# A change to a kernel

A Trainium2 kernel in Tile for eight cores. Each change is traced through the code before it is run; then its result is given, and at the end why.

## The inputs

From the reference program:

~~~python
D_MODEL = 1024
BATCH = 1
SEQ = 512
DEPTH = 2
RMS_EPS = 1e-5
SSD_EXPAND = 2
SSD_INNER = SSD_EXPAND * D_MODEL
SSD_HEAD_DIM = 64
SSD_HEADS = SSD_INNER // SSD_HEAD_DIM
SSD_STATE = 128
SSD_GROUPS = 4
SSD_HPG = SSD_HEADS // SSD_GROUPS
SSD_CONV = 4
SSD_CHUNK = 128
SSD_CONV_CH = SSD_INNER + 2 * SSD_GROUPS * SSD_STATE
ATTN_HEAD_DIM = 128
ATTN_KV_HEADS = D_MODEL // ATTN_HEAD_DIM
ATTN_PATTERNS = ((128, 1), (512, 4), (2048, 16))
ATTN_N_PAT = len(ATTN_PATTERNS)
ATTN_Q_HEADS = ATTN_N_PAT * ATTN_KV_HEADS
ATTN_OUT = ATTN_KV_HEADS * ATTN_HEAD_DIM
ATTN_BLOCK = 128
ROPE_THETA = 500000.0
ROPE_DIM = ATTN_HEAD_DIM // 4
FFN_HIDDEN = -(-8 * D_MODEL // (3 * 256)) * 256
_SEGMENTS = (SSD_INNER, SSD_CONV_CH, SSD_HEADS, ATTN_Q_HEADS * ATTN_HEAD_DIM,
             ATTN_OUT, ATTN_OUT, D_MODEL, D_MODEL)
IN_SPLITS = tuple(int(s) for s in np.cumsum(_SEGMENTS)[:-1])
N_IN = int(sum(_SEGMENTS))
kernel_name = "hybrid_ssd_dilated_attn_gated_block"
def setup_float32(seed: int = 0) -> dict:
    key = jax.random.key(0)
    ks = jax.random.split(key, 16)
    f32 = jnp.float32
    def dense(k, shape, fan_in):
        return jax.random.normal(k, shape, f32) * fan_in ** -0.5
    def gain(k, shape):
        return 1.0 + 0.02 * jax.random.normal(k, shape, f32)
    dt0 = jnp.exp(jax.random.uniform(ks[5], (DEPTH, SSD_HEADS), f32, math.log(1e-3), math.log(1e-1)))
    return {
        "x": jax.random.normal(ks[0], (BATCH, SEQ, D_MODEL), f32),
        "norm_mix": gain(ks[1], (DEPTH, D_MODEL)),
        "w_in": dense(ks[2], (DEPTH, D_MODEL, N_IN), D_MODEL),
        "conv_w": dense(ks[3], (DEPTH, SSD_CONV, SSD_CONV_CH), SSD_CONV),
        "conv_b": 0.02 * jax.random.normal(ks[4], (DEPTH, SSD_CONV_CH), f32),
        "dt_bias": dt0 + jnp.log(-jnp.expm1(-dt0)),
        "a_log": jnp.log(jax.random.uniform(ks[6], (DEPTH, SSD_HEADS), f32, 1.0, 16.0)),
        "d_skip": gain(ks[7], (DEPTH, SSD_HEADS)),
        "ssd_norm": gain(ks[8], (DEPTH, SSD_INNER)),
        "w_ssd_branch": dense(ks[9], (DEPTH, SSD_INNER, D_MODEL), SSD_INNER),
        "w_attn_branch": dense(ks[10], (DEPTH, ATTN_OUT, D_MODEL), ATTN_OUT),
        "w_out": dense(ks[11], (DEPTH, D_MODEL, D_MODEL), D_MODEL),
        "norm_ffn": gain(ks[12], (DEPTH, D_MODEL)),
        "w_gate_up": dense(ks[13], (DEPTH, D_MODEL, 2 * FFN_HIDDEN), D_MODEL),
        "w_down": dense(ks[14], (DEPTH, FFN_HIDDEN, D_MODEL), FFN_HIDDEN),
        "norm_final": gain(ks[15], (D_MODEL,)),
    }
def setup_float32(seed=0):
    import zlib
    import numpy as np
    out = dict(_drawn_inputs(seed))
    spreads = {}
    factors = {'d_skip': 6.041, 'ssd_norm': 3.761, 'norm_ffn': 2.96, 'norm_final': 2.858}
    for name, (base, spread) in spreads.items():
        noise = np.random.default_rng([zlib.crc32(name.encode()), seed]).standard_normal(out[name].shape)
        drawn = base * np.exp(spread * noise) if base else spread * noise
        out[name] = __import__('jax').numpy.asarray(drawn.astype(out[name].dtype))
    for name, factor in factors.items():
        out[name] = (out[name] * factor).astype(out[name].dtype)
    return out
def setup_inputs():
    return {k: jnp.asarray(v).astype(jnp.bfloat16) for k, v in setup_float32(0).items()}
~~~

## The kernel

This version passes the check below.

~~~python
import ml_dtypes
import numpy as np
import concourse.bass as bass
from concourse import mybir
A = mybir.AluOpType
F = mybir.ActivationFunctionType
X = mybir.AxisListType.X
BF = mybir.dt.bfloat16
F32 = mybir.dt.float32
I32 = mybir.dt.int32
D = 1024
S = 512
L = 2
T = 256
NH = S // T
EPS = 1e-5
FF = 2816
FC = FF // 8
FT = (128, 128, 96)
NEG = -1e30
ALL = (("core_a", "core_b", "hbm"),)
C8 = ("core_a", "core_b", "hbm")
def input_shard_spec():
    return {
        "dt_bias": (None, C8),
        "a_log": (None, C8),
        "d_skip": (None, C8),
        "ssd_norm": (None, C8),
        "w_ssd_branch": (None, None, C8),
        "w_attn_branch": (None, None, C8),
        "w_out": (None, None, C8),
        "norm_ffn": (None, C8),
        "w_down": (None, None, C8),
        "norm_final": (C8,),
    }
def _tables():
    i = np.arange(128)
    ident = np.eye(128, dtype=np.float32)
    upper = (i[:, None] <= i[None, :]).astype(np.float32)
    rot = np.zeros((128, 128), np.float32)
    for d in range(16):
        rot[d + 16, d] = 1.0
        rot[d, d + 16] = 1.0
    q = i[:, None]
    k = i[None, :]
    def bias(ok):
        return np.where(ok, 0.0, NEG).astype(np.float32)
    m1 = np.concatenate([bias(k >= q), bias(k <= q)], axis=1)
    def dil(n):
        same = (q - k) % n == 0
        return np.concatenate([bias(same)] * 3 + [bias(same & (k <= q))], axis=1)
    ones = np.ones((128, T), np.float32)
    bf = ml_dtypes.bfloat16
    cb = np.concatenate([ident, upper, rot, ones], axis=1).astype(bf)
    cm = np.concatenate([m1, dil(4), dil(16)], axis=1).astype(bf)
    cf = np.concatenate([ident, upper, np.ones((128, 128), np.float32)], axis=1)
    inv = 500000.0 ** (-np.arange(0, 32, 2, dtype=np.float32) / 32)
    ang = np.arange(S, dtype=np.float32)[:, None] * inv[None, :].astype(np.float32)
    cos, sin = np.cos(ang).T, np.sin(ang).T
    rope = np.stack([np.concatenate([cos, cos]), np.concatenate([-sin, sin])], axis=1)
    sel = np.zeros((8, 8), np.float32)
    for r in range(8):
        sel[r, r - r % 2] = sel[r, r - r % 2 + 1] = 1.0
    return cb, cm, cf, rope.astype(bf), sel
def kernel(tc, ins, outs):
    from contextlib import ExitStack
    with ExitStack() as es:
        es.enter_context(tc.nc.allow_low_precision(reason="bf16 activations"))
        _body(es, tc, ins, outs)
def _body(es, tc, ins, outs):
    nc = tc.nc
    V, SC, G, PE = nc.vector, nc.scalar, nc.gpsimd, nc.tensor
    GRP = [list(range(8))]
    pid = nc.partition_id()
    grp = pid // 2
    cp = es.enter_context(tc.sbuf_pool(name="const", bufs=1))
    wp = es.enter_context(tc.sbuf_pool(name="weights", bufs=2))
    lp = es.enter_context(tc.sbuf_pool(name="layer", bufs=2))
    ap = es.enter_context(tc.sbuf_pool(name="act", bufs=2))
    sp = es.enter_context(tc.sbuf_pool(name="small", bufs=4))
    pmm = es.enter_context(tc.psum_pool(name="pmm", bufs=3))
    pat = es.enter_context(tc.psum_pool(name="pat", bufs=1))
    pms = es.enter_context(tc.psum_pool(name="pms", bufs=2))
    cb_np, cm_np, cf_np, rope_np, sel_np = _tables()
    ready, last = {}, {}
    dma = [0.0]
    now = [0.0]
    live = {}
    SLOTS = {"mm": 3, "ms": 2, "sc": 1}
    busy = dict.fromkeys(("PE", "V", "SC", "G"), 0.0)
    def key(ap):
        return ap.tensor.name, ap.offset, tuple(ap.shape)
    def when(ap):
        k = key(ap)
        return ready.get(k, last.get(k[0], 0.0))
    def wrote(ap, t):
        k = key(ap)
        ready[k] = t
        last[k[0]] = max(last.get(k[0], 0.0), t)
    def is_ap(v):
        return hasattr(v, "tensor") and hasattr(v, "free_size")
    def elems(ap):
        n = 1
        for d in ap.shape[1:]:
            n *= d
        return n
    def dma_est(dst, run, t0=None):
        n = 1
        for d in dst.shape:
            n *= d
        begin = max(dma[0], now[0] + 1.5 if t0 is None else t0)
        dma[0] = begin + n * 2 / 360e3 * (2 if run < 256 else 1)
        k = dst.tensor.name
        last[k] = max(last.get(k, 0.0), dma[0] + 0.5)
    xr = ins["x"][0].rearrange("(t p) d -> p t d", p=128)
    xts = [ap.tile([128, 2, D], BF, name=f"xt{i}", tag=f"ya{i}", bufs=1) for i in range(2)]
    def load_x(t):
        dst = xts[t // 2][:, t % 2, :]
        dma_est(dst, 1024)
        nc.sync.dma_start(out=dst, in_=xr[:, t, :])
    warm = cp.tile([1, 1], F32, name="warm")
    V.memset(warm[:], 0.0)
    SC.activation(warm[:], warm[:], F.Exp)
    load_x(0)
    load_x(1)
    rown = ap.tile([8, 128], BF, name="rown", bufs=1)
    nc.scalar.dma_start(rown[:], ins["norm_mix"][0].rearrange("(a c) -> a c", c=128))
    cb = cp.tile([128, cb_np.shape[1]], BF, name="cb")
    nc.scalar.dma_start(cb[:], nc.inline_tensor(cb_np, name="cb_t")[:])
    ident, upper, rot = cb[:, 0:128], cb[:, 128:256], cb[:, 256:384]
    last[cb[:].tensor.name] = last[rown[:].tensor.name] = 4.2
    ones = cb[:, 384 : 384 + T]
    rows = ap.tile([10, 1024], BF, name="rows", tag="pr0", bufs=1)
    V.memset(rows[:], 0.0)
    cwv = ins["conv_w"][:, :, :].rearrange("l j n -> (l j) n")
    for q, (off, c) in enumerate(((pid * 256, 256), (grp * 128 + 2048, 128), (grp * 128 + 2560, 128))):
        o_ = (0, 256, 384)[q]
        nc.gpsimd.dma_start(rows[0:8, o_ : o_ + c], cwv[:, bass.ds(off, c)])
        nc.gpsimd.dma_start(rows[8:10, o_ : o_ + c], ins["conv_b"][:, bass.ds(off, c)])
    heads = cp.tile([128, 3, L, 4], F32, name="heads")
    for n, nm in enumerate(("dt_bias", "a_log", "d_skip")):
        nc.gpsimd.dma_start(
            heads[:, n, :, :],
            ins[nm][:, :].flatten().unsqueeze(0).to_broadcast([128, 8]).rearrange("p (l h) -> p l h", l=L),
        )
    nc.gpsimd.dma_start(rows[0:2, 512:768], ins["ssd_norm"][:, :])
    nc.gpsimd.dma_start(rows[0:2, 768:896], ins["norm_ffn"][:, :])
    nc.gpsimd.dma_start(rows[0:1, 896:1024], ins["norm_mix"][1:2, bass.ds(pid * 128, 128)])
    nc.gpsimd.dma_start(rows[1:2, 896:1024], ins["norm_final"][:].unsqueeze(0))
    rope = cp.tile([32, 2, S], BF, name="rope")
    sel = cp.tile([128, 8], F32, name="sel")
    nc.gpsimd.dma_start(
        out=sel[:], in_=nc.inline_tensor(sel_np, name="sel_t")[bass.ds(pid, 1), :].to_broadcast([128, 8])
    )
    last[rows[:].tensor.name] = last[sel[:].tensor.name] = 20.0
    last[heads[:].tensor.name] = 6.0
    cf = cp.tile([128, cf_np.shape[1]], F32, name="cf")
    cm = cp.tile([128, cm_np.shape[1]], BF, name="cm")
    xo = cp.tile([128, 4, 128], BF, name="xo")
    m1, m2, m3 = cm[:, 0:256], cm[:, 256:768], cm[:, 768:1280]
    identf, upperf, onesf = cf[:, 0:128], cf[:, 128:256], cf[:, 256:384]
    w_in = [ins["w_in"][l].rearrange("(k p) n -> p k n", p=128) for l in range(L)]
    W = [{}, {}]
    queue = []
    marks = {None}
    def use(l, name):
        while any(q[2] == (l, name) for q in queue):
            queue.pop(0)[1](None)
        return W[l][name]
    def start(l, name, shape, bufs, pieces, need=None):
        for n, (sl, src) in enumerate(pieces):
            def go(after, n=n, sl=sl, src=src):
                if n == 0:
                    W[l][name] = wp.tile(shape, BF, name="w_" + name, bufs=bufs)
                dst = sl(W[l][name])
                if after is not None:
                    V.tensor_copy(dst[(slice(0, 1),) + (0,) * (len(dst.shape) - 2) + (slice(0, 1),)], after)
                    busy["V"] += 0.07
                dma_est(dst, dst.shape[-1])
                nc.sync.dma_start(out=dst, in_=src)
            if l == 0:
                go(None)
            else:
                queue.append((need, go, (l, name)))
    def pump(after, n=1):
        for _ in range(n):
            if queue and queue[0][0] in marks:
                queue.pop(0)[1](after)
    def load_in(l, name, segs):
        pieces, o = [], 0
        for off, c in segs:
            pieces.append((lambda t, o=o, c=c: t[:, :, o : o + c], w_in[l][:, :, bass.ds(off, c)]))
            o += c
        start(l, name, [128, 8, o], 1, pieces, ("proj", 0, 1))
    def load_weights(l):
        load_in(l, "x", [(pid * 256 + 2048, 256)])
        load_in(l, "bc", [(grp * 128 + 4096, 128), (grp * 128 + 4608, 128)])
        load_in(l, "vdt", [(pid * 128 + 9248, 128), (pid * 4 + 5120, 4)])
        if l == 0:
            dma_est(cf[:], 384)
            nc.sync.dma_start(cf[:], nc.inline_tensor(cf_np, name="cf_t")[:])
            dma_est(rope[:], 512)
            nc.sync.dma_start(rope[:], nc.inline_tensor(rope_np, name="rope_t")[:])
        load_in(
            l, "qk",
            [(pid * 128 + 5152, 128), (pid * 128 + 6176, 128), (pid * 128 + 7200, 128), (pid * 128 + 8224, 128)],
        )
        if l == 0:
            dma_est(cm[:], 1280)
            nc.sync.dma_start(cm[:], nc.inline_tensor(cm_np, name="cm_t")[:])
            load_x(2)
            load_x(3)
        load_in(l, "z", [(pid * 256, 256)])
        load_in(l, "g", [(pid * 128 + 10272, 128), (pid * 128 + 11296, 128)])
        if l == 0:
            dma_est(xo[:], 128)
            nc.sync.dma_start(out=xo[:], in_=xr[:, :, bass.ds(pid * 128, 128)])
        for nm, key in (("att", "w_attn_branch"), ("o", "w_out")):
            src = ins[key][l].rearrange("(k p) n -> p k n", p=128)
            start(l, nm, [128, 8, 128], 2, [(lambda t: t[:], src)])
        src = ins["w_ssd_branch"][l].rearrange("(k p) n -> p k n", p=128)
        start(
            l, "ssd", [128, 16, 128], 2,
            [(lambda t, k=k: t[:, k : k + 8, :], src[:, k : k + 8, :]) for k in (0, 8)],
        )
        wgu = ins["w_gate_up"][l].rearrange("(k p) n -> p k n", p=128)
        start(
            l, "gu", [128, 8, 2, FC], 1,
            [(lambda t, g=g: t[:, :, g, :], wgu[:, :, bass.ds(pid * FC + g * FF, FC)]) for g in range(2)],
            ("ffn", 0, 1),
        )
        wd = ins["w_down"][l].rearrange("(r f) n -> f r n", r=8)
        start(
            l, "dn", [128, 8, 3, 128], 1,
            [
                (lambda t, i=i, c=c: t[:c, :, i, :], wd[i * 128 : i * 128 + c, :, :])
                for i, c in enumerate(FT)
            ],
            ("down", 0, 1),
        )
    load_weights(0)
    load_weights(1)
    par = cp.tile([128, 8, 10], F32, name="par")
    parn = cp.tile([128, 8], F32, name="parn")
    pn0 = pms.tile([128, 8], BF, name="ms")
    PE.transpose(pn0[:], rown[:], ident[:8, :8])
    V.tensor_copy(parn[:], pn0[:])
    def pc(i, r):
        return par[:, i, r : r + 1]
    def col(key, n=0):
        if key == "nm0":
            return parn[:, n : n + 1]
        if key == "nm":
            return pc(7, 0)
        if key == "fin":
            return pc(7, 1)
        return pc(4 + n, key[1]) if key[0] == "sn" else pc(6, key[1])
    half = cp.tile([128, 4, 10], F32, name="half")
    aneg = cp.tile([128, L, 4], F32, name="aneg")
    def do(eng, meth, *a, **k):
        aps = [v for v in list(a) + list(k.values()) if is_ap(v)]
        n = max(elems(v) for v in aps)
        wide = any(v.dtype == F32 and elems(v) > 16 for v in aps)
        ptr = sum(1 for v in aps[1:] if elems(v) == 1)
        if eng is PE:
            n = elems(a[0])
            f32 = any(v.dtype == F32 for v in aps[1:])
            name, cost, lat = "PE", n * 0.00051 * (4 if f32 else 1) + 0.002, 0.2
        elif eng is V:
            f = 1.04 if wide or meth in ("scalar_tensor_tensor", "tensor_reduce") else 0.55
            if meth == "tensor_scalar" and ptr:
                f = max(f, 0.75)
            name, cost, lat = "V", 0.068 + n * f * 0.001, 0.13
        elif eng is SC:
            name, cost, lat = "SC", 0.05 + n * 0.00084 + (0.093 if ptr else 0), 0.2
        else:
            name, cost, lat = "G", 0.07 + n * 0.002, 0.2
        outs_ = [a[0]] + ([k["accum_out"]] if "accum_out" in k else [])
        yield "op", name, max((when(v) for v in aps), default=0.0)
        t = now[0] + cost
        busy[name] = t
        for v in outs_:
            wrote(v, t + lat)
        r_ = getattr(eng, meth)(*a, **k)
        print('EST', getattr(r_,'ins',r_).name, name, round(now[0],3), round(cost,3), meth, a[0].tensor.name)
    def spare(tag):
        return sorted(live.setdefault(tag, [0.0] * SLOTS[tag]))
    def psum(pool, shape, dt, tag):
        yield "slot", tag
        free = spare(tag)
        t0 = free.pop(0)
        live[tag] = free
        t = pool.tile(shape, dt, name=tag)
        last[t[:].tensor.name] = t0
        return t
    def free(tag):
        live[tag].append(now[0] + 0.5)
    def allgather(dst, src, pat_, hf):
        yield "op", "G", when(src)
        n = 1
        for d in dst.shape:
            n *= d
        start = max(now[0] + 0.9, dma[0])
        end = start + n * 2 / 360e3
        dma[0] = end
        busy["G"] = now[0] + 0.15
        wrote(dst, end + 0.8)
        print('EST', 'AG', 'DMA', round(now[0],3), round(end+0.8-now[0],3), 'ag', dst.tensor.name)
        with tc.collective(replica_groups=GRP, shared_outs=[dst], sems=1, stream=hf) as cc:
            inc = cc.remote_dma_broadcast_einops(dst, src, remote_sem=cc.sems[0], repeat=pat_)
            cc.wait_inc(cc.sems[0], inc, acquire=[dst])
    def tmp(shape, dt, name, hf, bufs=1):
        return ap.tile(shape, dt, name=name, tag=f"{name}{hf}", bufs=bufs)
    def tiny(shape, name, hf, dt=F32):
        return sp.tile(shape, dt, name=name, tag=f"{name}{hf}", bufs=2)
    def params():
        prow = yield from psum(pmm, [128, 8, 16], BF, "mm")
        for i in range(8):
            yield from do(PE, "transpose", prow[:, i, 0:10], rows[:, i * 128 : (i + 1) * 128], ident[:10, :10])
        yield from do(V, "tensor_copy", par[:], prow[:, :, 0:10])
        free("mm")
        yield from do(V, "tensor_scalar", half[:], par[:, 0:4, :], 0.5, None, A.mult)
        yield from do(SC, "activation", aneg[:], heads[:, 1, :, :], F.Exp)
        yield from do(V, "tensor_scalar", aneg[:], aneg[:], -1.0, None, A.mult)
    def rsqrt(v, w, hf):
        y = tiny([128, w], "rs_y", hf)
        yield from do(V, "tensor_scalar", y[:].bitcast(I32), v.bitcast(I32), -0.5, float(0x5F3759DF), A.mult, A.add)
        for _ in range(2):
            t = tiny([128, w], "rs_t", hf)
            yield from do(V, "tensor_tensor", t[:], y[:], y[:], A.mult)
            yield from do(V, "scalar_tensor_tensor", t[:], t[:], -0.5, v, A.mult, A.mult)
            y2 = tiny([128, w], "rs_y", hf)
            yield from do(V, "scalar_tensor_tensor", y2[:], t[:], 1.5, y[:], A.add, A.mult)
            y = y2
        return y
    hT = cp.tile([128, S], F32, name="hT")
    U = {}
    LS = {}
    def own_x():
        po = yield from psum(pms, [128, S], BF, "ms")
        for b in range(4):
            yield from do(PE, "transpose", po[:, b * 128 : (b + 1) * 128], xo[:, b, :], ident)
        yield from do(V, "tensor_copy", hT[:], po[:])
        free("ms")
    def first_u(hf):
        u = tmp([128, 8, T], BF, "g8", hf, 3)
        ss = tiny([128, 2], "ss0", hf)
        junk = ap.tile([128, D], BF, name="junk", tag="pr1", bufs=1)
        for b in range(2):
            yield from do(SC, "activation", junk[:], xts[hf][:, b, :], F.Square, accum_out=ss[:, b : b + 1])
        yield from do(V, "tensor_scalar", ss[:], ss[:], 1.0 / D, EPS, A.mult, A.add)
        r = yield from rsqrt(ss[:], 2, hf)
        xn = tmp([128, 2, D], BF, "g8", hf, 3)
        for b in range(2):
            yield from do(V, "tensor_scalar", xn[:, b, :], xts[hf][:, b, :], r[:, b : b + 1], None, A.mult)
        for k in range(0, 8, 2):
            p = yield from psum(pmm, [128, 2, T], BF, "mm")
            for kk in range(2):
                for b in range(2):
                    yield from do(PE, "transpose",
                        p[:, kk, b * 128 : (b + 1) * 128], xn[:, b, (k + kk) * 128 : (k + kk + 1) * 128], ident
                    )
            yield from do(V, "tensor_scalar", u[:, k, :], p[:, 0, :], col("nm0", k), None, A.mult)
            yield from do(SC, "mul", u[:, k + 1, :], p[:, 1, :], col("nm0", k + 1))
            free("mm")
        U[0, hf] = (u, None)
    def layer_state(l):
        raw = lp.tile([128, 4, S + 3], BF, name="raw")
        qk = lp.tile([128, 4, S], BF, name="qk")
        vt = lp.tile([128, 4, 128], BF, name="vt")
        st = lp.tile([128, 256], F32, name="st")
        dg = lp.tile([128, 4, 5, 128], BF, name="dg")
        LS[l] = dict(raw=raw, qk=qk, vt=vt, st=st, dg=dg)
        yield from do(V, "memset", raw[:, :, 0:3], 0.0)
    def diags(l):
        dg = LS[l]["dg"]
        for i in range(4):
            for j in range(5):
                r = 8 + l if j == 4 else 4 * l + j
                yield from do(V, "tensor_scalar", dg[:, i, j, :], ident, half[:, i, r : r + 1], None, A.mult)
    def in_proj(l, hf, o):
        t0 = hf * T
        u, row = U[l, hf]
        if row is not None:
            rr = yield from row(BF)
            for k in range(8):
                yield from do(V, "tensor_tensor", u[:, k, :], u[:, k, :], rr[:], A.mult)
        me = (l, hf)
        def mm2(wt, c0, c1):
            p = yield from psum(pmm, [128, 2, T], F32, "mm")
            for i, c in enumerate((c0, c1)):
                for k in range(8):
                    yield from do(PE, "matmul", p[:, i, :], wt[:, k, c : c + 128], u[:, k, :], start=(k == 0), stop=(k == 7))
            return p
        xc = tmp([128, 4, T], BF, "xc", hf)
        o["xc"] = xc
        def conv(n, p):
            ls = LS[l]
            raw, dg = ls["raw"], ls["dg"]
            yield from do(SC, "copy", raw[:, 2 * n : 2 * n + 2, 3 + t0 : 3 + t0 + T], p[:])
            free("mm")
            yield "need", ("lstate", l)
            p = yield from psum(pmm, [128, 2, T], F32, "mm")
            for i in range(2):
                for j in range(4):
                    yield from do(PE, "matmul",
                        p[:, i, :], dg[:, 2 * n + i, j, :], raw[:, 2 * n + i, t0 + j : t0 + j + T],
                        start=(j == 0), stop=False,
                    )
                yield from do(PE, "matmul", p[:, i, :], dg[:, 2 * n + i, 4, :], ones, start=False, stop=True)
            th = tmp([128, 2, T], BF, f"th{n}", hf)
            yield from do(SC, "activation", th[:], p[:], F.Tanh)
            yield from do(V, "scalar_tensor_tensor", xc[:, 2 * n : 2 * n + 2, :], th[:], 1.0, p[:], A.add, A.mult)
            free("mm")
        def steps(pv):
            dtr = tiny([128, 2, 4], "dtr", hf)
            yield from do(V, "tensor_tensor",
                dtr[:], pv[:, :, 128:132], heads[:, 0, l, :].unsqueeze(1).to_broadcast([128, 2, 4]), A.add
            )
            yield from do(SC, "copy", LS[l]["vt"][:, 2 * hf : 2 * hf + 2, :], pv[:, :, 0:128])
            free("mm")
            f8 = [tiny([128, 8], f"sp{i}", hf) for i in range(5)]
            xv = dtr[:].rearrange("p b h -> p (b h)")
            yield from do(V, "scalar_tensor_tensor", f8[0][:], xv, -1.0, xv, A.mult, A.min)
            yield from do(SC, "activation", f8[1][:], f8[0][:], F.Exp)
            yield from do(V, "tensor_scalar", f8[2][:], f8[1][:], 2.0, None, A.add)
            yield from do(V, "reciprocal", f8[2][:], f8[2][:])
            yield from do(V, "tensor_tensor", f8[1][:], f8[1][:], f8[2][:], A.mult)
            yield from do(V, "tensor_tensor", f8[2][:], f8[1][:], f8[1][:], A.mult)
            yield from do(V, "tensor_scalar", f8[3][:], f8[2][:], 1.0 / 13, None, A.mult)
            for c in (11, 9, 7, 5, 3):
                yield from do(V, "scalar_tensor_tensor", f8[3][:], f8[3][:], 1.0 / c, f8[2][:], A.add, A.mult)
            yield from do(V, "scalar_tensor_tensor", f8[3][:], f8[3][:], 1.0, f8[1][:], A.add, A.mult)
            yield from do(V, "tensor_scalar", f8[4][:], xv, 0.0, None, A.max)
            dt = tiny([128, 2, 4], "dt", hf)
            yield from do(V, "scalar_tensor_tensor", dt[:].rearrange("p b h -> p (b h)"), f8[3][:], 2.0, f8[4][:], A.mult, A.add)
            adt = tiny([128, 2, 4], "adt", hf)
            yield from do(V, "tensor_tensor", adt[:], dt[:], aneg[:, l, :].unsqueeze(1).to_broadcast([128, 2, 4]), A.mult)
            ahl = tiny([128, 2, 2, 4], "ahl", hf, BF)
            yield from do(V, "tensor_copy", ahl[:, 0, :, :], adt[:])
            yield from do(V, "tensor_tensor", ahl[:, 1, :, :], adt[:], ahl[:, 0, :, :], A.subtract)
            o.update(dt=dt, adt=adt, ahl=ahl)
        def rotary(n, p):
            qk = LS[l]["qk"][:, 2 * n : 2 * n + 2, t0 : t0 + T]
            if n == 0:
                yield from do(SC, "copy", qk, p[:])
            else:
                yield from do(SC, "copy", qk[:, 0, :], p[:, 0, :])
                yield from do(SC, "mul", qk[:, 1, :], p[:, 1, :], 128.0**-0.5)
            free("mm")
            p = yield from psum(pmm, [128, 2, T], F32, "mm")
            for i in range(2):
                yield from do(PE, "matmul", p[:, i, :], rot, qk[:, i, :], start=True, stop=True)
            rt = tmp([32, 2, T], BF, "rt", hf)
            yield from do(V, "tensor_tensor",
                qk[0:32, :, :], qk[0:32, :, :],
                rope[:, 0, t0 : t0 + T].unsqueeze(1).to_broadcast([32, 2, T]), A.mult,
            )
            yield from do(V, "tensor_tensor",
                rt[:], p[0:32, :, :], rope[:, 1, t0 : t0 + T].unsqueeze(1).to_broadcast([32, 2, T]), A.mult
            )
            free("mm")
            yield from do(V, "tensor_tensor", qk[0:32, :, :], qk[0:32, :, :], rt[:], A.add)
        def gate_z(pz):
            th = tmp([128, 2, T], BF, "th0", hf)
            yield from do(SC, "activation", th[:], pz[:], F.Tanh, scale=0.5)
            zs = tmp([128, 2, T], BF, "zs", hf)
            yield from do(V, "scalar_tensor_tensor", zs[:], th[:], 1.0, pz[:], A.add, A.mult)
            free("mm")
            o["zs"] = zs
        def gates(p):
            gt = tmp([128, 2, T], BF, "gt", hf)
            yield from do(SC, "activation", gt[:], p[:], F.Tanh, scale=0.5)
            free("mm")
            o["gt"] = gt
        for n, nm in enumerate(("x", "bc")):
            p = yield from mm2(use(l, nm), 0, 128)
            yield "spawn", conv(n, p), ("conv", n, me), 0
        pv = yield from psum(pmm, [128, 2, 132], F32, "mm")
        for b in range(2):
            for k in range(8):
                yield from do(PE, "matmul",
                    pv[:, b, :], u[:, k, b * 128 : (b + 1) * 128], use(l, "vdt")[:, k, :], start=(k == 0), stop=(k == 7)
                )
        yield "spawn", steps(pv), ("dt", me), 0
        for n in range(2):
            p = yield from mm2(use(l, "qk"), 256 * n, 256 * n + 128)
            yield "spawn", rotary(n, p), ("rot", n, me), 1
        pz = yield from psum(pmm, [128, 2, T], F32, "mm")
        for b in range(2):
            for k in range(8):
                yield from do(PE, "matmul", pz[:, b, :], u[:, k, b * 128 : (b + 1) * 128], use(l, "z")[:, k, :], start=(k == 0), stop=(k == 7))
        yield "spawn", gate_z(pz), ("z", me), 0
        p = yield from mm2(use(l, "g"), 0, 128)
        yield "spawn", gates(p), ("g", me), 1
        yield "mark", ("proj", l, hf)
    def ssd(l, hf, o):
        me = (l, hf)
        yield "need", ("conv", 0, me)
        yield "need", ("conv", 1, me)
        ls, xc = LS[l], o["xc"]
        ss = tiny([128, 2], "ssg", hf)
        ys = []
        def bch(t):
            return t.unsqueeze(2).to_broadcast([128, 4, 64])
        for b in range(2):
            c = 2 * hf + b
            tk = slice(b * 128, (b + 1) * 128)
            pt = yield from psum(pms, [128, 3, 128], BF, "ms")
            for i in range(3):
                yield from do(PE, "transpose", pt[:, i, :], xc[:, i, tk], ident)
            xs = tmp([128, 3, 128], BF, "xs", hf)
            yield from do(SC, "copy", xs[:], pt[:])
            free("ms")
            xs4 = xs[:, 0:2, :].rearrange("p a c -> p (a c)").rearrange("p (h c) -> p h c", h=4)
            pc = yield from psum(pms, [128, 128], F32, "ms")
            yield from do(PE, "matmul", pc[:], xc[:, 2, tk], xc[:, 3, tk], start=True, stop=True)
            cbm = tmp([128, 128], BF, "cbm", hf)
            yield from do(V, "tensor_tensor", cbm[:], pc[:], upper, A.mult)
            free("ms")
            pump(cbm[0:1, 0:1])
            xd = tmp([128, 4, 64], BF, "xd", hf)
            yield from do(V, "tensor_tensor", xd[:], xs4, bch(heads[:, 2, l, :]), A.mult)
            yield "need", ("dt", me)
            dt, adt, ahl = o["dt"], o["adt"], o["ahl"]
            pa = yield from psum(pms, [128, 2, 4], F32, "ms")
            yield from do(PE, "matmul", pa[:, 0, :], upperf, adt[:, b, :], start=True, stop=True)
            yield from do(PE, "matmul", pa[:, 1, :], onesf, adt[:, b, :], start=True, stop=True)
            pb = yield from psum(pms, [128, 4, 128], F32, "ms")
            for h in range(4):
                for n in range(2):
                    yield from do(PE, "matmul",
                        pb[:, h, :], ahl[:, n, b, h : h + 1].to_broadcast([128, 128]), upper,
                        start=(n == 0), stop=(n == 1),
                    )
            ac = tiny([128, 3, 4], "ac", hf)
            yield from do(V, "tensor_copy", ac[:, 0:2, :], pa[:])
            free("ms")
            yield from do(V, "tensor_tensor", ac[:, 2, :], ac[:, 1, :], ac[:, 0, :], A.subtract)
            dm = tmp([128, 4, 128], F32, "dm", hf)
            for h in range(4):
                if h < 2:
                    yield from do(V, "tensor_scalar", dm[:, h, :], pb[:, h, :], ac[:, 0, h : h + 1], 0.0, A.subtract, A.min)
                else:
                    yield from do(SC, "activation", dm[:, h, :], pb[:, h, :], F.Relu, bias=ac[:, 0, h : h + 1], scale=-1.0)
            free("ms")
            ld = tmp([128, 4, 128], BF, "ld", hf)
            yield from do(SC, "activation", ld[:, 0:2, :], dm[:, 0:2, :], F.Exp)
            yield from do(SC, "activation", ld[:, 2:4, :], dm[:, 2:4, :], F.Exp, scale=-1.0)
            ea = tiny([128, 3, 4], "ea", hf)
            yield from do(SC, "activation", ea[:], ac[:], F.Exp)
            xdt = tmp([128, 4, 64], BF, "xdt", hf)
            yield from do(V, "tensor_tensor", xdt[:], xs4, bch(dt[:, b, :]), A.mult)
            m = tmp([128, 4, 128], BF, "m", hf)
            yield from do(V, "tensor_tensor", m[:], ld[:], cbm[:].unsqueeze(1).to_broadcast([128, 4, 128]), A.mult)
            py = yield from psum(pms, [128, 4, 64], F32, "ms")
            for h in range(4):
                yield from do(PE, "matmul", py[:, h, :], m[:, h, :], xdt[:, h, :], start=True, stop=True)
            if c < 3:
                xde = tmp([128, 4, 64], BF, "xde", hf)
                yield from do(V, "tensor_tensor", xde[:], xdt[:], bch(ea[:, 2, :]), A.mult)
            y = tmp([128, 4, 64], BF, "y", hf)
            yield from do(V, "tensor_tensor", y[:], xd[:], py[:], A.add)
            free("ms")
            st = ls["st"]
            if c > 0:
                yield "need", ("state", l, c - 1)
                pof = yield from psum(pms, [128, 4, 64], F32, "ms")
                yield from do(PE, "matmul", pof[:].rearrange("p h c -> p (h c)"), xc[:, 3, tk], ls["stb"][:], start=True, stop=True)
                yo = tmp([128, 4, 64], BF, "yo", hf)
                yield from do(V, "tensor_tensor", yo[:], pof[:], bch(ea[:, 0, :]), A.mult)
                free("ms")
                yield from do(V, "tensor_tensor", y[:], y[:], yo[:], A.add)
            if c < 3:
                pst = yield from psum(pms, [128, 256], F32, "ms")
                yield from do(PE, "matmul", pst[:], xs[:, 2, :], xde[:].rearrange("p h c -> p (h c)"), start=True, stop=True)
                stb = ap.tile([128, 256], BF, name="stb")
                if c == 0:
                    yield from do(V, "tensor_copy", st[:], pst[:])
                else:
                    s4 = st[:].rearrange("p (h c) -> p h c", h=4)
                    yield from do(V, "tensor_tensor", s4, s4, bch(ea[:, 1, :]), A.mult)
                    yield from do(V, "tensor_tensor", st[:], st[:], pst[:], A.add)
                free("ms")
                yield from do(SC, "copy", stb[:], st[:])
                ls["stb"] = stb
                yield "mark", ("state", l, c)
            yield "need", ("z", me)
            yz = tmp([128, 256], BF, "yz", hf, 2)
            yield from do(V, "tensor_tensor", yz[:], y[:].rearrange("p h c -> p (h c)"), o["zs"][:, b, :], A.mult)
            jk = tmp([128, 256], BF, "jk", hf)
            yield from do(SC, "activation", jk[:], yz[:], F.Square, scale=512.0**-0.5, accum_out=ss[:, b : b + 1])
            ys.append(yz)
        sg = tiny([128, 8, 2], "sg", hf)
        yield from allgather(sg[:], ss[:], "R p b -> S p R b", f"s{hf}")
        sm = tiny([128, 2, 8], "sm", hf)
        yield from do(V, "scalar_tensor_tensor",
            sm[:], sg[:].rearrange("p r b -> p b r"), 2 * EPS,
            sel[:].unsqueeze(1).to_broadcast([128, 2, 8]), A.add, A.mult,
        )
        tot = tiny([128, 2], "tot", hf)
        yield from do(V, "reduce_sum", tot[:], sm[:], axis=X)
        r = yield from rsqrt(tot[:], 2, hf)
        yn = tmp([128, 2, 256], BF, "yn", hf)
        for b in range(2):
            yield from do(V, "tensor_scalar", yn[:, b, :], ys[b][:], r[:, b : b + 1], None, A.mult)
        pt = yield from psum(pms, [128, 2, T], BF, "ms")
        for b in range(2):
            for a in range(2):
                yield from do(PE, "transpose", pt[:, a, b * 128 : (b + 1) * 128], yn[:, b, a * 128 : (a + 1) * 128], ident)
        yt = tmp([128, 2, T], BF, "yt", hf)
        yield from do(SC, "mul", yt[:, 0, :], pt[:, 0, :], col(("sn", l), 0))
        yield from do(V, "tensor_scalar", yt[:, 1, :], pt[:, 1, :], col(("sn", l), 1), None, A.mult)
        free("ms")
        ya = tmp([128, 8, 2, T], BF, "ya", hf)
        yield from allgather(ya[:], yt[:], "R p a t -> S p R a t", f"s{hf}")
        o["ya"] = ya
    def attention(l, hf, o):
        yield "need", ("dt", (l, hf))
        for h in range(hf + 1):
            yield "need", ("rot", 0, (l, h))
            yield "need", ("rot", 1, (l, h))
        ls = LS[l]
        at = tmp([128, T], BF, "at", hf)
        for b in range(2):
            j = 2 * hf + b
            n = (j + 1) * 128
            n1 = min(2, j + 1) * 128
            tq = slice(j * 128, (j + 1) * 128)
            sc = yield from psum(pat, [128, 1536], F32, "sc")
            base = 128 if j == 2 else (256 if j == 3 else 0)
            offs = {}
            pos = base
            order = (1, 2, 0) if j == 2 else (0, 1, 2)
            for g in order:
                nb = (n1 if g == 0 else n) // 128
                for i in range(nb):
                    kb = j + 1 - nb + i
                    offs[g, kb] = pos
                    pos += 128
            runs = []
            for g in order:
                for kb in sorted(k for (gg, k) in offs if gg == g):
                    o_ = offs[g, kb]
                    if runs and runs[-1][0] == g and o_ % 512 != 0:
                        runs[-1][3] += 1
                    else:
                        runs.append([g, kb, o_, 1])
            mk = (m1, m2, m3)
            for g, kb, o_, cnt in runs:
                w_ = cnt * 128
                dst = sc[:, o_ : o_ + w_]
                mo = (2 if g == 0 else 4) * 128 - (j + 1 - kb) * 128
                yield from do(PE, "matmul", dst, ls["qk"][:, g, tq], ls["qk"][:, 3, kb * 128 : kb * 128 + w_], start=True, stop=False)
                yield from do(PE, "matmul", dst, ident, mk[g][:, mo : mo + w_], start=False, stop=True)
            nm = tiny([128, 1], "nm", hf)
            yield from do(V, "tensor_reduce", nm[:], sc[:, base:pos], X, A.max, negate=True)
            pump(nm[0:1, 0:1])
            pr = ap.tile([128, 1536], BF, name="pr", tag=f"pr{hf}", bufs=1)
            rs = tiny([128, 1], "rs", hf)
            yield from do(SC, "activation", pr[:, base:pos], sc[:, base:pos], F.Exp, bias=nm[:], scale=1.0, accum_out=rs[:])
            free("sc")
            ri = tiny([128, 1], "ri", hf)
            yield from do(V, "reciprocal", ri[:], rs[:])
            dgn = tmp([128, 128], BF, "dgn", hf)
            yield from do(V, "tensor_scalar", dgn[:], ident, ri[:], None, A.mult)
            ptp = yield from psum(pms, [128, 4, 128], F32, "ms")
            for kb in range(j + 1):
                gs = [g for g in range(3) if (g, kb) in offs]
                for i, g in enumerate(gs):
                    yield from do(PE, "matmul",
                        ptp[:, kb, :], pr[:, offs[g, kb] : offs[g, kb] + 128], dgn[:],
                        start=(i == 0), stop=(i == len(gs) - 1),
                    )
            pT = tmp([128, 4, 128], BF, "pT", hf)
            yield from do(SC, "copy", pT[:, : j + 1, :], ptp[:, : j + 1, :])
            free("ms")
            po_ = yield from psum(pms, [128, 128], F32, "ms")
            for kb in range(j + 1):
                yield from do(PE, "matmul", po_[:], ls["vt"][:, kb, :], pT[:, kb, :], start=(kb == 0), stop=(kb == j))
            yield from do(SC, "copy", at[:, b * 128 : (b + 1) * 128], po_[:])
            free("ms")
        aa = tmp([128, 8, T], BF, "g8", hf, 3)
        yield from allgather(aa[:], at[:], "R p t -> S p R t", f"a{hf}")
        o["aa"] = aa
    def merge(l, hf, o):
        ya, aa = o["ya"], o["aa"]
        yield "until", when(aa[:])
        p = yield from psum(pmm, [128, 2, T], F32, "mm")
        for r in range(8):
            yield from do(PE, "matmul", p[:, 1, :], use(l, "att")[:, r, :], aa[:, r, :], start=(r == 0), stop=(r == 7))
        for r in range(16):
            yield from do(PE, "matmul", p[:, 0, :], use(l, "ssd")[:, r, :], ya[:, r // 2, r % 2, :], start=(r == 0), stop=(r == 15))
        mt = tmp([128, 2, T], BF, "ld", hf)
        yield from do(V, "scalar_tensor_tensor", mt[:], o["gt"][:], 1.0, p[:], A.add, A.mult)
        free("mm")
        pump(mt[0:1, 0, 0:1])
        mg = tmp([128, T], BF, "yo", hf)
        yield from do(V, "tensor_tensor", mg[:], mt[:, 0, :], mt[:, 1, :], A.add)
        ma = tmp([128, 8, T], BF, "g8", hf, 3)
        yield from allgather(ma[:], mg[:], "R p t -> S p R t", f"s{hf}")
        o["ma"] = ma
    def stats(hf, res):
        ht = hT[:, hf * T : (hf + 1) * T]
        sq = tmp([128, T], BF, "y", hf)
        yield from do(V, "tensor_tensor", sq[:], ht, ht, A.mult)
        pn = yield from psum(pms, [128, 2], F32, "ms")
        for b in range(2):
            yield from do(PE, "matmul", pn[:, b : b + 1], sq[:, b * 128 : (b + 1) * 128], ones[:, 0:1], start=True, stop=True)
        ps = tiny([128, 2], "psn", hf)
        yield from do(V, "tensor_scalar", ps[:], pn[:], 1.0 / D, EPS / 8, A.mult, A.add)
        free("ms")
        sg = tiny([128, 8, 2], "sg", hf)
        yield from allgather(sg[:], ps[:], "R p b -> S p R b", f"a{hf}")
        res["sg"] = sg
    def scale(hf, res):
        tot = tiny([128, 2], "tot", hf)
        yield from do(V, "reduce_sum", tot[:], res["sg"][:].rearrange("p r b -> p b r"), axis=X)
        return (yield from rsqrt(tot[:], 2, hf))
    def norm_gather(l, hf, p, wcol, key_, dt):
        ht = hT[:, hf * T : (hf + 1) * T]
        yield from do(V, "scalar_tensor_tensor", ht, p, 0.5, ht, A.mult, A.add)
        free("mm")
        pump(hT[0:1, hf * T : hf * T + 1])
        us = tmp([128, T], BF, "us", hf)
        yield from do(SC, "mul", us[:], ht, wcol)
        res = {}
        yield "spawn", stats(hf, res), ("stats", key_, l, hf), 0
        u = tmp([128, 8, T], BF, "g8", hf, 3)
        yield from allgather(u[:], us[:], "R p t -> S p R t", f"s{hf}")
        def row(dt):
            yield "need", ("stats", key_, l, hf)
            r = yield from scale(hf, res)
            pr = yield from psum(pms, [128, T], F32, "ms")
            for b in range(2):
                yield from do(PE, "matmul",
                    pr[:, b * 128 : (b + 1) * 128], r[:, b : b + 1].to_broadcast([128, 128]), identf,
                    start=True, stop=True,
                )
            rr = ap.tile([128, T], dt, name="rr", tag=f"rr{hf}", bufs=1)
            yield from do(SC, "copy", rr[:], pr[:])
            free("ms")
            return rr
        return u, row
    def w_out(l, hf, o):
        ma = o["ma"]
        yield "until", when(ma[:])
        p = yield from psum(pmm, [128, 2, T], F32, "mm")
        for r in range(8):
            yield from do(PE, "matmul", p[:, 0, :], use(l, "o")[:, r, :], ma[:, r, :], start=(r == 0), stop=(r == 7))
        o["uf"] = yield from norm_gather(l, hf, p[:, 0, :], col(("nf", l)), "f", F32)
    def ffn(l, hf, o):
        u, row = o["uf"]
        w = use(l, "gu")
        o["has"] = has = []
        def rstd():
            o["rr"] = yield from row(F32)
        def hidden(i, c, p):
            if i:
                yield "need", ("ha", i - 1, l, hf)
            yield "need", ("rr", l, hf)
            rr = o["rr"]
            gu = tmp([128, 2, T], BF, "m", hf)
            yield from do(V, "tensor_tensor", gu[:c], p[:c], rr[:c].unsqueeze(1).to_broadcast([c, 2, T]), A.mult)
            free("mm")
            pump(gu[0:1, 0, 0:1])
            th = tmp([128, T], BF, "xdt", hf)
            yield from do(SC, "activation", th[:c], gu[:c, 0, :], F.Tanh, scale=0.5)
            sg = tmp([128, T], BF, "xde", hf)
            yield from do(V, "tensor_tensor", sg[:c], gu[:c, 0, :], gu[:c, 1, :], A.mult)
            hd = tmp([128, T], BF, "hd", hf, 2)
            yield from do(V, "scalar_tensor_tensor", hd[:c], th[:c], 1.0, sg[:c], A.add, A.mult)
            ha = tmp([128, 8, T], BF, "g8", hf, 3)
            yield from allgather(ha[:c], hd[:c], "R p t -> S p R t", f"s{hf}")
            has.append(ha)
        yield "spawn", rstd(), ("rr", l, hf), 0
        yield "until", when(u[:])
        for i, c in enumerate(FT):
            p = yield from psum(pmm, [128, 2, T], F32, "mm")
            for g in range(2):
                for k in range(8):
                    yield from do(PE, "matmul",
                        p[:c, g, :], w[:, k, g, i * 128 : i * 128 + c], u[:, k, :], start=(k == 0), stop=(k == 7)
                    )
            yield "spawn", hidden(i, c, p), ("ha", i, l, hf), 0
        yield "mark", ("ffn", l, hf)
    def down(l, hf, o):
        has = o["has"]
        yield "need", ("ha", 1, l, hf)
        yield "until", when(has[1][: FT[1]])
        p = yield from psum(pmm, [128, 2, T], F32, "mm")
        for i, c in enumerate(FT):
            yield "need", ("ha", i, l, hf)
            for r in range(8):
                yield from do(PE, "matmul",
                    p[:, 0, :], use(l, "dn")[:c, r, i, :], has[i][:c, r, :],
                    start=(i == 0 and r == 0), stop=(i == 2 and r == 7),
                )
        yield "mark", ("down", l, hf)
        if l + 1 < L:
            U[l + 1, hf] = yield from norm_gather(l, hf, p[:, 0, :], col("nm"), "m", BF)
        else:
            yield from final(hf, p[:, 0, :])
    def final(hf, p):
        ht = hT[:, hf * T : (hf + 1) * T]
        yield from do(V, "scalar_tensor_tensor", ht, p, 0.5, ht, A.mult, A.add)
        free("mm")
        hw = ap.tile([128, T], F32, name="hw", tag=f"yn{hf}", bufs=1)
        yield from do(SC, "mul", hw[:], ht, col("fin"))
        res = {}
        yield "spawn", stats(hf, res), ("stats", "o", hf), 0
        pf = yield from psum(pms, [128, 2, 128], F32, "ms")
        for b in range(2):
            yield from do(PE, "transpose", pf[:, b, :], hw[:, b * 128 : (b + 1) * 128], identf)
        fo = tmp([128, 2, 128], BF, "us", hf)
        yield from do(SC, "copy", fo[:], pf[:])
        free("ms")
        fa = tmp([128, 2, 8, 128], BF, "g8", hf, 3)
        yield from allgather(fa[:], fo[:], "R p b c -> S p b R c", f"s{hf}")
        yield "need", ("stats", "o", hf)
        r = yield from scale(hf, res)
        ob = tmp([128, 2, D], BF, "g8", hf, 3)
        for b in range(2):
            src = fa[:, b, :, :].rearrange("p r c -> p (r c)")
            if b:
                yield from do(SC, "mul", ob[:, b, :], src, r[:, b : b + 1])
            else:
                yield from do(V, "tensor_scalar", ob[:, b, :], src, r[:, b : b + 1], None, A.mult)
            t = hf * T + b * 128
            nc.sync.dma_start(out=outs[0][0, t : t + 128, :], in_=ob[:, b, :])
    def layer(l, hf):
        o = {}
        if hf:
            yield "need", ("proj", l, 0)
        yield "rank", 3
        yield from in_proj(l, hf, o)
        yield "rank", 1
        yield "spawn", attention(l, hf, o), ("attn", l, hf), 1
        yield "spawn", ssd(l, hf, o), ("ssd", l, hf), 0
        yield "need", ("attn", l, hf)
        yield "need", ("ssd", l, hf)
        yield "need", ("g", (l, hf))
        yield "rank", 0
        yield from merge(l, hf, o)
        yield from w_out(l, hf, o)
        yield "rank", 1
        yield from ffn(l, hf, o)
        yield from down(l, hf, o)
    def stream(hf):
        if hf:
            yield "need", ("proj", 0, 0)
            yield from own_x()
        yield from first_u(hf)
        for l in range(L):
            yield from layer(l, hf)
    def setup(l):
        yield from layer_state(l)
        if l == 0:
            yield from params()
        else:
            yield "need", ("state", 0, 2)
        yield from diags(l)
    class Stream:
        def __init__(self, gen, rank, done=None):
            self.gen, self.rank, self.done, self.req, self.clock = gen, rank, done, None, 0.0
    def drive(streams):
        def advance(s):
            while True:
                try:
                    s.req = next(s.gen)
                except StopIteration:
                    streams.remove(s)
                    marks.add(s.done)
                    return
                kind = s.req[0]
                if kind == "spawn":
                    child = Stream(s.req[1], s.req[3], s.req[2])
                    child.clock = now[0]
                    streams.append(child)
                    advance(child)
                elif kind == "mark":
                    marks.add(s.req[1])
                elif kind == "rank":
                    s.rank = s.req[1]
                else:
                    return
        for s in list(streams):
            advance(s)
        while streams:
            moved = False
            for s in list(streams):
                if s in streams and s.req[0] == "need" and s.req[1] in marks:
                    advance(s)
                    moved = True
            if moved:
                continue
            slots = [s for s in streams if s.req[0] == "slot" and spare(s.req[1])]
            if slots:
                advance(min(slots, key=lambda s: (max(spare(s.req[1])[0] - now[0], 0.0), s.rank)))
                continue
            ops = [s for s in streams if s.req[0] in ("op", "until")]
            start = {id(s): max(busy[s.req[1]], s.req[2]) if s.req[0] == "op" else s.req[1] for s in ops}
            first = min(start.values())
            s = min((s for s in ops if start[id(s)] <= first + 0.05), key=lambda s: (s.rank, start[id(s)]))
            now[0] = start[id(s)]
            advance(s)
    eng = mybir.EngineType
    with tc.manual_schedule(engines={eng.PE, eng.DVE, eng.Activation}):
        drive([Stream(stream(0), 1), Stream(stream(1), 2), Stream(setup(0), 2, ("lstate", 0)), Stream(setup(1), 3, ("lstate", 1))])
~~~

## The check

Each version is built for the chip and then run in the instruction-level simulator with its race detector on. The run must end, and the outputs must be finite and agree with the reference within bounds. A version can fail by a data race, a semaphore race, a deadlock, NaN or inf, wrong values, a read of memory that it has not written, or a refusal by the build. The simulator fills memory that was never written with NaN and refuses most reads of bytes that still belong to an earlier tile. Tile gives a tile its slot at its first write; tiles of one tag take their slots in the order in which the code first writes them, while other ready work may be reordered; a deadlock over slots is found when the kernel is built.

## Change 1, to the kernel above

~~~diff
--- before.py
+++ after.py
@@ -88,6 +88,7 @@
     live = {}
     SLOTS = {"mm": 3, "ms": 2, "sc": 1}
     busy = dict.fromkeys(("PE", "V", "SC", "G"), 0.0)
+    born = {}
     def key(ap):
         return ap.tensor.name, ap.offset, tuple(ap.shape)
     def when(ap):
@@ -276,7 +277,8 @@
         else:
             name, cost, lat = "G", 0.07 + n * 0.002, 0.2
         outs_ = [a[0]] + ([k["accum_out"]] if "accum_out" in k else [])
-        yield "op", name, max((when(v) for v in aps), default=0.0)
+        reads = [when(v) for v in aps if not any(v is w for w in outs_)]
+        yield "op", name, max(reads + [born.get(a[0].tensor.name, 0.0)])
         t = now[0] + cost
         busy[name] = t
         for v in outs_:
@@ -291,7 +293,7 @@
         t0 = free.pop(0)
         live[tag] = free
         t = pool.tile(shape, dt, name=tag)
-        last[t[:].tensor.name] = t0
+        born[t[:].tensor.name] = t0
         return t
     def free(tag):
         live[tag].append(now[0] + 0.5)
@@ -314,14 +316,15 @@
     def tiny(shape, name, hf, dt=F32):
         return sp.tile(shape, dt, name=name, tag=f"{name}{hf}", bufs=2)
     def params():
+        yield from do(SC, "activation", aneg[:], heads[:, 1, :, :], F.Exp)
+        yield from do(V, "tensor_scalar", aneg[:], aneg[:], -1.0, None, A.mult)
+        yield "mark", "aneg"
         prow = yield from psum(pmm, [128, 8, 16], BF, "mm")
         for i in range(8):
             yield from do(PE, "transpose", prow[:, i, 0:10], rows[:, i * 128 : (i + 1) * 128], ident[:10, :10])
         yield from do(V, "tensor_copy", par[:], prow[:, :, 0:10])
         free("mm")
         yield from do(V, "tensor_scalar", half[:], par[:, 0:4, :], 0.5, None, A.mult)
-        yield from do(SC, "activation", aneg[:], heads[:, 1, :, :], F.Exp)
-        yield from do(V, "tensor_scalar", aneg[:], aneg[:], -1.0, None, A.mult)
     def rsqrt(v, w, hf):
         y = tiny([128, w], "rs_y", hf)
         yield from do(V, "tensor_scalar", y[:].bitcast(I32), v.bitcast(I32), -0.5, float(0x5F3759DF), A.mult, A.add)
@@ -434,6 +437,7 @@
             yield from do(V, "tensor_scalar", f8[4][:], xv, 0.0, None, A.max)
             dt = tiny([128, 2, 4], "dt", hf)
             yield from do(V, "scalar_tensor_tensor", dt[:].rearrange("p b h -> p (b h)"), f8[3][:], 2.0, f8[4][:], A.mult, A.add)
+            yield "need", "aneg"
             adt = tiny([128, 2, 4], "adt", hf)
             yield from do(V, "tensor_tensor", adt[:], dt[:], aneg[:, l, :].unsqueeze(1).to_broadcast([128, 2, 4]), A.mult)
             ahl = tiny([128, 2, 2, 4], "ahl", hf, BF)
~~~

### Trace

1. The diff, in order.
   - `born = {}`: a Python dict of times, no device memory.
   - `do`: the time in `yield "op"` drops operands that are `outs_` objects and adds `born` of the output tensor.
   - `psum`: the slot time goes to `born` instead of `last`.
   - `params`: the two `aneg` instructions move ahead of the `prow` transposes, followed by `yield "mark", "aneg"`.
   - `steps`: `yield "need", "aneg"` before the `adt` multiply.
   - No shape, tag, bank or pool size changes.

2. What can the estimator affect? `drive` picks the next stream by these times, and `manual_schedule` fixes the PE, DVE and Activation order to emission order. Times create no data edges, so the risks are a reader emitted before its writer, and a slot's new writer emitted before its old readers.

3. How large is the shift? An accumulating matmul previously saw `when(p[:, i, :])` of its predecessor, 0.2 late. At N=256 a step was about 0.13+0.2; now it is 0.13. A 16-matmul `mm2` falls from about 5 to about 2.1 estimated units, so PE work moves earlier.

4. Is `aneg` written before it is read? `setup(0)` runs the memset, Exp (`heads` estimated at 6.0) and the multiply by -1.0, then marks. `steps` stops on the need after `free("mm")`, so it holds no PSUM slot that `params` might want. The mark precedes the `prow` request, so no cycle forms. Both operands are the same legal APs as before.

5. Do other shared tiles have guards?
   - `par`, `half` and `dg` are reached through `("lstate", l)`, which `conv` needs, and `ssd` needs `conv`.
   - `LS[l]` is set during the first `advance`.
   - `vt` of half 0 is read by attention of half 1 without its own need. That copy is rank 0 and comes before the `free("mm")` of `steps(l,0)`, while half 1 starts only after `("proj", l, 0)`.
   - `hT` comes from `own_x`, behind `("proj",0,0)`; its first reader sits behind attention, SSD and several gathers.

6. Does `rows` (tag `pr0`, one slot) lose its readers in time? Attention of half 0 writes `pr` in the same tag with no need on `params`. DMA estimates: x tiles end 2.96, `x` 4.4, `bc` 7.3, `vdt` 8.8, `qk` 15.1 plus 0.5. Two `mm2` runs and rotary, then the `z` and `g` projections, put the scores past 24. The `rows` transposes become ready at 20.0 with rank 2, above the rank 3 of `in_proj`. Over four units of margin remain on the estimate.

7. `rt` has one slot per half: can the second rotary write it before the first one's add? Both rotaries are rank 1. The first is spawned a whole `mm2` (2.1) earlier. If V is congested, equal starts go to the earlier stream in the list. After the first `rt` write, its add is 0.13 late, and what fits in is the second's `qk` multiply, about 0.35; the add then wins the tie. `th0` (`gate_z` near 22, `conv` after the diags near 27) is read by `gate_z` before `conv` writes it.

8. PSUM slots: `spare` must be non-empty, and `free` follows the emitted reader, so bank reuse is sound. One nested hold exists: `ssd` takes `pa`, then asks for `pb`, with two `ms` slots. Could both halves hold `pa`? That would leave `drive` with nothing to run. The halves overlap in time, but the window is two matmuls of four columns and any wait for the second slot. Printed lines do not exclude it.

9. `prow` now requests `mm` after `aneg`, near 6.3, and holds it to about 20.4. Two slots remain; `conv` frees before its `lstate` need, and rank 2 beats `in_proj` for a slot. `g8` (three slots) stays ordered inside each half's chain: `ha` 2 follows the last `uf` matmul.

10. In-place calls passing one object twice (`ht`, `s4`) lose only an estimate; Tile still tracks the accesses. The Trainium skill warns that a same-engine read-after-write on VectorE needs a semaphore; Tile adds those from traced accesses.

11. Weighing: data order is mostly carried by marks and generator order. The riskiest new access is the `aneg` read in `adt`, closed by `yield "need", "aneg"`. The residual risk is a slot deadlock from shifted order (steps 6 to 8), possible but not shown. A pass is forecast.

Verdict before the run: it passes the check (chance of passing: 77 in 100).

### Result

The version passed the check.

## Why change 1 passed

A near version read memory that it had not written, or went out of bounds:

~~~text
concourse.bass_interp.WorkerFailure: Worker process crashed during simulation: 1 (exit code 1), 2 (exit code 1), 3 (exit code 1), 4 (exit code 1), 5 (exit code 1), 6 (exit code 1), 7 (exit code 1), 8 (exit code 1)
Worker 1 raised RuntimeError: Attempt to read data for sbuf tensor aneg_202 (id: 32) accessed memory that's uninitialized
(The other workers' errors are in this exception's `raised`, and on stderr.)
~~~

From that version to this one:

~~~diff
--- before.py
+++ after.py
@@ -317,4 +317,7 @@
         return sp.tile(shape, dt, name=name, tag=f"{name}{hf}", bufs=2)
     def params():
+        yield from do(SC, "activation", aneg[:], heads[:, 1, :, :], F.Exp)
+        yield from do(V, "tensor_scalar", aneg[:], aneg[:], -1.0, None, A.mult)
+        yield "mark", "aneg"
         prow = yield from psum(pmm, [128, 8, 16], BF, "mm")
         for i in range(8):
@@ -323,6 +326,4 @@
         free("mm")
         yield from do(V, "tensor_scalar", half[:], par[:, 0:4, :], 0.5, None, A.mult)
-        yield from do(SC, "activation", aneg[:], heads[:, 1, :, :], F.Exp)
-        yield from do(V, "tensor_scalar", aneg[:], aneg[:], -1.0, None, A.mult)
     def rsqrt(v, w, hf):
         y = tiny([128, w], "rs_y", hf)
@@ -437,4 +438,5 @@
             dt = tiny([128, 2, 4], "dt", hf)
             yield from do(V, "scalar_tensor_tensor", dt[:].rearrange("p b h -> p (b h)"), f8[3][:], 2.0, f8[4][:], A.mult, A.add)
+            yield "need", "aneg"
             adt = tiny([128, 2, 4], "adt", hf)
             yield from do(V, "tensor_tensor", adt[:], dt[:], aneg[:, l, :].unsqueeze(1).to_broadcast([128, 2, 4]), A.mult)
~~~

The risk lay in the new emission order. The change drops the output operands' times from `do`, so instructions are emitted earlier, while `manual_schedule` keeps PE, DVE and Activation in emission order. The emission order has to place each writer before its reader.

`aneg` was the place where that broke in the near version. Its writers run in `params`, its reader is the `adt` multiply in `steps`, a different stream, and the estimate orders them only by time: `when` returns 0.0 for a tensor nobody has written yet. The near version has the new estimates but keeps the Exp and the multiply by -1.0 at the end of `params`, behind `prow`, whose transposes wait for `rows` at an estimated 20.0. `steps` reached `adt` first, and the simulator reported `aneg_202` as "memory that's uninitialized".

In this version the two writers precede `prow`, `yield "mark", "aneg"` follows them, and `yield "need", "aneg"` stands directly before the read. In the kernel before the change no mark protected `aneg`: only the slower estimates, with 0.2 added for each matmul of an accumulation, kept `steps` late enough. The deciding rule comes from the code and the message: a tile must be written in emission order before it is read.

On a chip. No chip run of this version is shown, and a pass in the simulator leaves that open.

The trace in hindsight. The forecast was right. Step 4 decided it, with step 2 giving the mechanism; step 11 names the `aneg` read and its closing line.

The numbers of step 3 recount: at N=256 a bf16 matmul costs 256 × 0.00051 + 0.002 = 0.133. Before the change each of the 15 matmuls after the first waited 0.2 more, the first of the second column through `last`, so the old total is 16 × 0.133 + 15 × 0.2, about 5.1; the new one is 16 × 0.133, about 2.1. The DMA times of step 6 also recount from `dma_est`.

Steps 6, 7 and 8 rested on estimated times, a guess about order. The pass settles their doubts for this build: the `pr0` slot, the `rt` slot and the nested `pa`/`pb` hold.

To carry over. When a change alters the time estimates that decide emission order under a manual schedule, list each tile written in one stream and read in another, and check that a mark and need or generator order, not a time alone, puts the writer first.
